# A change to a kernel

A Trainium2 kernel in Tile. Each change is traced through the code before it is run; then its result is given, and at the end why.

## The inputs

From the reference program:

~~~python
D_MODEL = 1024
BATCH = 1
SEQ = 512
DEPTH = 1
CHUNK = 64
SUB_CHUNK = 16
HG_DK = 128
HG_HEADS = D_MODEL // HG_DK
HG_DV = D_MODEL // HG_HEADS
HG_FD = HG_HEADS * HG_DK
HG_DI = HG_HEADS * HG_DV
LB_TAIL_LOGIT = 2.0
GM_BLOCK = 128
GM_WIDTH = D_MODEL
GM_GROUPS = 8
GM_CG = GM_WIDTH // GM_GROUPS
D_FF = -(-8 * D_MODEL // (3 * 256)) * 256
IN_WIDTH = 2 * HG_FD + 2 * HG_DI + 2 * GM_WIDTH + 2 * D_MODEL
IN_SPLITS = (HG_FD, 2 * HG_FD, 2 * HG_FD + HG_DI, 2 * HG_FD + 2 * HG_DI,
             2 * HG_FD + 2 * HG_DI + GM_WIDTH, 2 * HG_FD + 2 * HG_DI + 2 * GM_WIDTH,
             2 * HG_FD + 2 * HG_DI + 2 * GM_WIDTH + D_MODEL)
DEEPNORM_ALPHA = (2.0 * DEPTH) ** 0.25
DEEPNORM_BETA = (8.0 * DEPTH) ** -0.25
LN_EPS = 1e-5
RMS_EPS = 1e-6
kernel_name = "hybrid_hgrn2_gmlp_deepnorm_adaln_block"
_first_inputs = setup_inputs
_narrow_inputs = setup_inputs
~~~

The reference program's inputs, by name, type and shape:

~~~text
x: float32 [1, 512, 1024]
c: float32 [1, 1024]
w_ada: float32 [1, 1024, 6144]
b_ada: float32 [1, 6144]
w_in: float32 [1, 1024, 8192]
b_gate: float32 [1, 2, 1024]
hgrn_lb_logits: float32 [2, 1024]
hgrn_norm_w: float32 [1, 128]
w_proj_a: float32 [1, 1024, 1024]
gmlp_ln_w: float32 [1, 1024]
gmlp_ln_b: float32 [1, 1024]
gmlp_ws: float32 [1, 8, 128, 128]
gmlp_bs: float32 [1, 8, 128]
w_proj_b: float32 [1, 1024, 1024]
w_out: float32 [1, 1024, 1024]
ln1_w: float32 [1, 1024]
ln1_b: float32 [1, 1024]
w_ffn_in: float32 [1, 1024, 5632]
w_ffn_out: float32 [1, 2816, 1024]
ln2_w: float32 [1, 1024]
ln2_b: float32 [1, 1024]
~~~

## The kernel

This version passes the check below. Parts that the changes do not touch are left out, as marked.

~~~python
from contextlib import ExitStack
import concourse.bass as bass
import concourse.tile as tile
from concourse import mybir
from concourse.masks import make_identity
F32 = mybir.dt.float32
F32R = mybir.dt.float32r
U8 = mybir.dt.uint8
AF = mybir.ActivationFunctionType
OP = mybir.AluOpType
AX = mybir.AxisListType
PSUM = bass.MemoryType.PSUM
P = 128
T = 512
NT = T // P
D = 1024
KT = D // P
NH = 8
DFF = 2816
NF = DFF // P
ALPHA = 2.0 ** 0.25
LN_EPS = 1e-5
RMS_EPS = 1e-6
LNEXP = "natural_log_exp_and_others"
SUBS = [(0, 16), (16, 32), (48, 48), (96, 64)]
SK = 160
def f32(ap):
    return ap.bitcast(F32)
class Big:
    def __init__(self, pool, n, dtype, name, tag):
        self.u = []
        self.add(pool, n, dtype, name, tag)
    def add(self, pool, n, dtype, name, tag):
        for _ in range(n // 4):
            self.u.append(pool.tile([P, 4, 512], dtype, name=f"{name}{len(self.u)}", tag=tag))
    def __getitem__(self, j):
        return self.u[j // 4][:, j % 4, :]
def body(ctx, tc, x, c, w_ada, b_ada, w_in, b_gate, lb_logits, norm_w, w_proj_a, g_ln_w, g_ln_b,
         g_ws, g_bs, w_proj_b, w_out, ln1_w, ln1_b, w_ffn_in, w_ffn_out, ln2_w, ln2_b, out):
    nc = tc.nc
    x, out = x[0], out[0]
    w_ada, b_ada, w_in, b_gate, norm_w = w_ada[0], b_ada[0], w_in[0], b_gate[0], norm_w[0]
    w_proj_a, g_ln_w, g_ln_b, g_ws, g_bs = w_proj_a[0], g_ln_w[0], g_ln_b[0], g_ws[0], g_bs[0]
    w_proj_b, w_out, ln1_w, ln1_b = w_proj_b[0], w_out[0], ln1_w[0], ln1_b[0]
    w_ffn_in, w_ffn_out, ln2_w, ln2_b = w_ffn_in[0], w_ffn_out[0], ln2_w[0], ln2_b[0]
    V, A, G, PE = nc.vector, nc.scalar, nc.gpsimd, nc.tensor
    cst = ctx.enter_context(tc.tile_pool(name="cst", bufs=1))
    st2 = ctx.enter_context(tc.tile_pool(name="st2", bufs=3))
    st4 = ctx.enter_context(tc.tile_pool(name="st4", bufs=1))
    sm = ctx.enter_context(tc.tile_pool(name="sm", bufs=4))
    wp = ctx.enter_context(tc.tile_pool(name="wp", bufs=2))
    ua = ctx.enter_context(tc.tile_pool(name="ua", bufs=12))
    acc = ctx.enter_context(tc.tile_pool(name="acc", bufs=4, space=PSUM))
    side = ctx.enter_context(tc.tile_pool(name="side", bufs=4, space=PSUM))
    ctx.enter_context(tc.manual_schedule(engines={mybir.EngineType.PE, mybir.EngineType.SP}))
    def acc_ps():
        return acc.tile([P, 512], F32, name="acc")
    def side_ps():
        return side.tile([P, 512], F32, name="sps")
    def s2(name="s2"):
        return st2.tile([P, 512], F32, name=name, tag="s2")
    def bcast_rows(dst, src_row, n):
        nc.sync.dma_start(dst, bass.AP(tensor=src_row.tensor, offset=src_row.offset, ap=[[0, P], [1, n]]))
    clock = [0]
    queued = [0]
    pending = []
    def later(n, fn):
        queued[0] += 1
        pending.append((clock[0] + n, queued[0], fn))
    def tick():
        clock[0] += 1
        run_due()
    def run_due(everything=False):
        while True:
            due = [e for e in pending if everything or e[0] <= clock[0]]
            if not due:
                return
            e = min(due, key=lambda e: e[:2])
            pending.remove(e)
            e[2]()
    class Block:
        def __init__(self, srcs, nk=8, ncol=256, pool=None):
            self.srcs, self.nk, self.ncol, self.pool = srcs, nk, ncol, pool
            self.raw = self.hl = None
        def view(self, t):
            return t[:, 0:self.nk * self.ncol].rearrange("p (k c) -> p k c", k=self.nk)
        def load(self, nk=None):
            if self.raw is not None:
                return
            self.raw = self.view(wp.tile([P, 2048], F32, name="raw", tag="raw"))
            o = 0
            for s in self.srcs:
                n = s.shape[1]
                for k in range(0, self.nk, nk or self.nk):
                    m = nk or self.nk
                    nc.sync.dma_start(self.raw[:, k:k + m, o:o + n], s[k * P:(k + m) * P, :].rearrange("(k p) c -> p k c", p=P))
                o += n
        def split_part(self, k, n, eng=V):
            if self.hl is None:
                self.load()
                if self.pool is None:
                    self.hl = [self.view(wp.tile([P, 2048], F32R, name=m, tag=m)) for m in ("whi", "wlo")]
                else:
                    self.hl = [self.view(p.tile([P, 2048], F32R, name="wu", tag="u")) for p in self.pool()]
            hi, lo = self.hl
            A.activation(hi[:, k:k + n, :], self.raw[:, k:k + n, :], AF.Copy)
            eng.tensor_tensor(lo[:, k:k + n, :], self.raw[:, k:k + n, :], f32(hi[:, k:k + n, :]), OP.subtract)
        def split(self):
            if self.hl is None:
                n = self.nk // 2
                for k in (0, n):
                    self.split_part(k, n)
    blocks = []
    bpos = [0]
    def get(lag=1):
        n = bpos[0]
        bpos[0] += 1
        blocks[n].split()
        def ahead():
            if n + 1 < len(blocks):
                blocks[n + 1].split()
            if n + 2 < len(blocks):
                blocks[n + 2].load()
        later(lag, ahead) if lag else ahead()
        return blocks[n].hl
    def mm3(ps, ah, al, bh, bl, start, stop):
        PE.matmul(ps, ah, bh, start=start, stop=False)
        PE.matmul(ps, ah, bl, start=False, stop=False)
        PE.matmul(ps, al, bh, start=False, stop=stop)
    def gemm_w(ps, w, cl, ah, al, t0=0, t1=T):
        for k in range(KT):
            mm3(ps[:, t0:t1], w[0][:, k, cl], w[1][:, k, cl], ah[k][:, t0:t1], al[k][:, t0:t1], k == 0, k == KT - 1)
            if k % 4 == 3:
                tick()
    def gemm_t(ps, w, tt, ah, al, k0=0, k1=KT):
        s = slice(tt * P, tt * P + P)
        for k in range(k0, k1):
            mm3(ps, ah[k][:, s], al[k][:, s], w[0][:, k, :], w[1][:, k, :], k == 0, k == KT - 1)
        if k1 == KT:
            tick()
    SEC = {n: i * D for i, n in enumerate(["q", "f", "i", "g", "u", "v", "ga", "gb"])}
    NL = 6
    def wcols(wd, c0, n):
        return wd[:, c0:c0 + n]
    for k in range(0, KT, 2):
        blocks.append(Block([w_in[k * P:(k + 2) * P, SEC["u"]:SEC["u"] + NL * P]], 2, NL * P))
    blocks.append(Block([wcols(w_in, SEC["u"] + NL * P, 256)]))
    blocks += [Block([wcols(w_in, SEC["v"] + q * 256, 256)]) for q in range(4)]
    blocks += [Block([wcols(w_in, SEC["gb"] + q * 256, 256)]) for q in range(4)]
    blocks += [Block([wcols(w_proj_b, q * 256, 256)]) for q in range(4)]
    blocks += [Block([wcols(w_in, SEC["i"] + q * 256, 256)]) for q in range(4)]
    fqg = [wcols(w_in, SEC[s] + h * P, P) for h in range(NH) for s in "fqg"]
    blocks += [Block(fqg[2 * i:2 * i + 2]) for i in range(12)]
    blocks += [Block([wcols(w_in, SEC["ga"] + q * 256, 256)]) for q in range(4)]
    blocks += [Block([wcols(w_proj_a, q * 256, 256)]) for q in range(4)]
    blocks += [Block([wcols(w_out, q * 256, 256)], pool=(None if q == 1 else (lambda: (ub, ua)) if q == 3 else (lambda: (ub, ub)))) for q in range(4)]
    for j in range(NF // 2):
        blocks.append(Block([wcols(w_ffn_in, j * 256, 256)], pool=(lambda: (ub, ub)) if j == 1 else None))
        blocks.append(Block([wcols(w_ffn_in, DFF + j * 256, 256)]))
    KB = [(0, 4), (4, 4), (8, 4), (12, 2), (14, 4), (18, 4)]
    for hf in range(2):
        blocks += [Block([w_ffn_out[k0 * P:(k0 + n) * P, hf * 512:(hf + 1) * 512]], n, 512) for k0, n in KB]
    ident = cst.tile([P, P], F32, name="ident")
    make_identity(nc, ident)
    one = st2.tile([P, P], F32, name="one", tag="s2")
    V.memset(one, 1.0)
    ones_r = cst.tile([P, P], F32R, name="ones")
    V.tensor_copy(ones_r, one)
    ones = f32(ones_r)
    mhalf = cst.tile([P, 4], F32, name="mhalf")
    V.memset(mhalf, -0.5)
    cond = cst.tile([P, 8], F32, name="cond")
    nc.scalar.dma_start(cond, c[0].rearrange("(a p) -> p a", p=P))
    A.activation(cond, cond, AF.Silu)
    par = cst.tile([P, P], F32, name="par")
    bmod = cst.tile([P, 8, 2], F32, name="bmod")
    bmod2 = cst.tile([P, 8, 2], F32, name="bmod2")
    mod1 = cst.tile([P, 8, 2], F32, name="mod1")
    mod2 = cst.tile([P, 8, 2], F32, name="mod2")
    hbg = cst.tile([P, 17], F32, name="hbg")
    hnw = hbg[:, 16:17]
    prow = st2.tile([P, P], F32, name="prow", tag="s2")
    V.memset(prow, 0.0)
    R_ADA, R_BG, R_LB, R_NW = 0, 48, 64, 80
    nc.scalar.dma_start(prow[R_ADA:R_ADA + 48, :], b_ada.rearrange("(a b) -> a b", b=P))
    nc.scalar.dma_start(prow[R_BG:R_BG + 16, :], b_gate.rearrange("g (a b) -> (g a) b", b=P))
    nc.scalar.dma_start(prow[R_LB:R_LB + 16, :], lb_logits.rearrange("g (a b) -> (g a) b", b=P))
    nc.scalar.dma_start(prow[R_NW:R_NW + 1, :], norm_w.rearrange("(a b) -> a b", b=P))
    xt = [ua.tile([P, 2, D], F32, name=f"x{i}", tag="u") for i in range(2)]
    def xtile(tt):
        return xt[tt // 2][:, tt % 2, :]
    def load_x(tts):
        for tt in tts:
            nc.sync.dma_start(xtile(tt), x[tt * P:(tt + 1) * P, :])
    load_x((0, 1))
    def ln_stats(xa):
        st = sm.tile([P, 2, 6], F32, name="bst")
        for i in range(2):
            V.bn_stats(st[:, i, :], xa[:, i * 512:(i + 1) * 512])
        return ln_fin(st)[1]
    def ln_fin(st):
        mv = sm.tile([P, 2], F32, name="mv")
        V.bn_aggr(mv, st)
        rn = sm.tile([P, 2], F32, name="rn")
        V.tensor_scalar(rn[:, 0:1], mv[:, 1:2], LN_EPS, None, op0=OP.add)
        G.tensor_tensor(rn[:, 0:1], rn[:, 0:1], mhalf[:, 0:1], OP.pow)
        V.scalar_tensor_tensor(rn[:, 1:2], mv[:, 0:1], -1.0, rn[:, 0:1], op0=OP.mult, op1=OP.mult)
        return mv, rn
    def affine(xa, mv, rn, wb):
        V.scalar_tensor_tensor(xa, xa, mv[:, 0:1], wb[:, 0, :], op0=OP.subtract, op1=OP.mult)
        V.scalar_tensor_tensor(xa, xa, rn[:, 0:1], wb[:, 1, :], op0=OP.mult, op1=OP.add)
    def normalise(dst, src, rn):
        A.activation(dst, src, AF.Identity, bias=rn[:, 1:2], scale=rn[:, 0:1])
    def ada_load(src):
        n = src.shape[1]
        raw = []
        for h in range(2):
            r = ua.tile([P, 4, 512], F32, name="ada", tag="u")
            for i in range(n):
                nc.sync.dma_start(r[:, :, i * 512 // n:(i + 1) * 512 // n],
                                  src[512 * h:512 * h + 512, i, :].rearrange("(k p) c -> p k c", p=P))
            raw.append(r)
        return raw
    def ada_acc(src, run=True):
        raw = ada_load(src)
        a = sm.tile([P, 512], F32, name="adaacc", tag="adaacc", bufs=2)
        def step(k, act=None):
            r = raw[k // 4][:, k % 4, :]
            if act is not None:
                A.activation(act, r, AF.Copy, scale=cond[:, k:k + 1])
            elif k:
                V.scalar_tensor_tensor(a, r, cond[:, k:k + 1], a, op0=OP.mult, op1=OP.add)
            else:
                V.tensor_scalar(a, r, cond[:, k:k + 1], None, op0=OP.mult)
        if not run:
            return a, step
        for k in range(8):
            step(k)
        return a, None
    def ada_cols(k, m, b, s0, run=True):
        src = w_ada[:, s0 * D:(s0 + 2) * D].rearrange("r (s c) -> r s c", s=2)[:, :, k * P:(k + 2) * P]
        a, step = ada_acc(src, run)
        def fin(parts=None, b=b, js=(0, 1)):
            ps = side_ps().rearrange("p (o c) -> p o c", c=P)
            parts = parts or [a]
            for o, (j, i) in enumerate((j, i) for j in js for i in range(2)):
                for n, s in enumerate(parts):
                    PE.matmul(ps[:, o, :], s[:, i * 256 + j * P:i * 256 + (j + 1) * P], ones, start=n == 0, stop=n == len(parts) - 1)
            ks = slice(k + js[0], k + js[-1] + 1)
            V.tensor_tensor(m[:, ks, :], ps[:, 0:2 * len(js), 0].rearrange("p (k s) -> p k s", s=2), b[:, ks, :], OP.add)
        return fin if run else (fin, step)
    def ada_row(s0, q, g):
        a, _ = ada_acc(w_ada[:, s0 * D + q * 512:s0 * D + (q + 1) * 512].rearrange("r (s c) -> r s c", s=1))
        hi = sm.tile([P, 512], F32R, name="adahi", tag="adaacc", bufs=2)
        lo = sm.tile([P, 512], F32R, name="adalo", tag="adalo", bufs=1)
        split_act(a, hi, lo)
        def fin():
            ps = side_ps()
            PE.matmul(ps, ones_r, hi, start=True, stop=False)
            PE.matmul(ps, ones_r, lo, start=False, stop=True)
            V.tensor_tensor(g[:, q * 512:(q + 1) * 512], g[:, q * 512:(q + 1) * 512], ps, OP.add)
        return fin
    def split_act(src, hi, lo):
        A.activation(hi, src, AF.Copy)
        V.tensor_tensor(lo, src, f32(hi), OP.subtract)
    uh = Big(ua, 8, F32R, "uh", "u")
    ul = Big(ua, 8, F32R, "ul", "u")
    es_b = ExitStack()
    ub = es_b.enter_context(tc.tile_pool(name="ub", bufs=5))
    gu = Big(ub, 8, F32, "gu", "u")
    lacc = [acc_ps() if j < 4 else side_ps() for j in range(NL)]
    tps = {}
    def warm(n):
        for _ in range(n):
            PE.matmul(lacc[NL - 1][:, 0:P], ones, ones, start=True, stop=True)
    def x_transpose(k, idle=()):
        tps[k] = side_ps()
        for tt in range(NT):
            if idle:
                warm(idle[tt])
            PE.transpose(tps[k][:, tt * P:(tt + 1) * P], xtile(tt)[:, k * P:(k + 1) * P], ident)
    def modulate(k):
        uf = s2("uf")
        A.activation(uf, tps[k], AF.Identity, bias=mod1[:, k, 0:1], scale=mod1[:, k, 1:2])
        A.activation(uh[k], uf, AF.Copy)
        V.tensor_tensor(ul[k], uf, f32(uh[k]), OP.subtract)
    def lead(k, w, half):
        js = [(lacc[j], slice(j * P, (j + 1) * P)) for j in range(half * NL // 2, (half + 1) * NL // 2)]
        wh, wl = w[0][:, k % 2, :], w[1][:, k % 2, :]
        for ps, cl in js:
            PE.matmul(ps, wh[:, cl], uh[k], start=k == 0, stop=False)
            PE.matmul(ps, wl[:, cl], uh[k], start=False, stop=False)
        for ps, cl in js:
            PE.matmul(ps, wh[:, cl], ul[k], start=False, stop=k == KT - 1)
    with tc.manual_schedule(engines={mybir.EngineType.DVE, mybir.EngineType.Activation, mybir.EngineType.Pool}):
        sts, mvs, rns = {}, {}, {}
        def x_stats(tt):
            sts[tt] = sm.tile([P, 2, 6], F32, name="bst")
            mvs[tt] = sm.tile([P, 2], F32, name="mv")
            rns[tt] = sm.tile([P, 2], F32, name="rn")
            for i in range(2):
                V.bn_stats(sts[tt][:, i, :], xtile(tt)[:, i * 512:(i + 1) * 512])
            V.bn_aggr(mvs[tt], sts[tt])
            V.tensor_scalar(rns[tt][:, 0:1], mvs[tt][:, 1:2], LN_EPS, None, op0=OP.add)
            V.tensor_scalar(rns[tt][:, 1:2], mvs[tt][:, 0:1], -1.0, None, op0=OP.mult)
            G.tensor_tensor(rns[tt][:, 0:1], rns[tt][:, 0:1], mhalf[:, 0:1], OP.pow)
            G.tensor_tensor(rns[tt][:, 1:2], rns[tt][:, 1:2], rns[tt][:, 0:1], OP.mult)
        def x_norm(tt):
            normalise(xtile(tt), xtile(tt), rns[tt])
        load_x((2, 3))
        ada = [ada_cols(0, mod1, bmod, 0, False)]
# ... lines 312 to 318 left out
        for tt in range(NT):
# ... lines 320 to 327 left out
        G.tensor_scalar(hbg[:, 16:17], par[:, R_NW:R_NW + 1], 0.5, None, op0=OP.mult)
        def steps(p, k0, k1):
            for k in range(k0, k1):
                ada[p][1](k)
        fin, step = ada[0]
        prod = [s2("prod") for _ in range(2)]
# ... lines 334 to 338 left out
        fin(prod, js=(0,))
# ... lines 340 to 342 left out
        fin(prod, js=(1,))
# ... lines 344 to 377 left out
        bpos[0] = KT // 2
    for j in range(NL):
        A.activation(gu[j], lacc[j], AF.Gelu)
    gate1 = st4.tile([P, D], F32, name="gate1", tag="gate")
    ada_jobs = [lambda k=k: ada_cols(k, mod2, bmod2, 3) for k in range(0, 8, 2)]
    ada_jobs += [lambda q=q: ada_row(2, q, gate1) for q in range(2)]
    def ada_next():
        if ada_jobs:
            later(4, ada_jobs.pop(0)())
    def zw(n, evac, ah=None, al=None, j0=0):
        for j in range(j0, j0 + n, 2):
            w = get()
            for i in range(2):
                ps = acc_ps()
                gemm_w(ps, w, slice(i * P, (i + 1) * P), ah or uh, al or ul)
                evac(j + i, ps)
    def zt(evac):
        for q in range(4):
            w = get()
            ada_next()
            for h in range(2):
                ps = acc_ps().rearrange("p (a b) -> p a b", a=2)
                for t in range(2):
                    gemm_t(ps[:, t, :], w, 2 * h + t, uh, ul)
                evac(h, q, ps)
    lnp = ua.tile([P, 2, D], F32, name="glnp", tag="u")
    bcast_rows(lnp[:, 0, :], g_ln_w, D)
    bcast_rows(lnp[:, 1, :], g_ln_b, D)
    bw = ua.tile([P, 2, D], F32, name="bw", tag="u")
    bsb = bw[:, 0, :].rearrange("p (g t) -> p g t", g=8)
    wT = bw[:, 1, :].rearrange("p (g t) -> p g t", g=8)
    bcast_rows(bw[:, 0, :], g_bs.rearrange("g t -> (g t)"), D)
    wst = st4.tile([P, 8, P], F32, name="wst", tag="s4")
    nc.sync.dma_start(wst, g_ws.rearrange("g t s -> t g s"))
    V.memset(wst[0:64, :, 64:128], 0.0)
    bcast_rows(gate1, b_ada[2 * D:3 * D], D)
    def w_transpose():
        for h in range(2):
            ps = side_ps()
            for g in range(4):
                PE.transpose(ps[:, g * P:(g + 1) * P], wst[:, 4 * h + g, :], ident)
            V.tensor_copy(wT[:, 4 * h:4 * h + 4, :], ps.rearrange("p (g t) -> p g t", g=4))
    zw(8 - NL, lambda j, ps: A.activation(gu[j], ps, AF.Gelu), j0=NL)
    later(8, w_transpose)
    gv = [ub.tile([P, 2, D], F32, name=f"gv{i}", tag="u") for i in range(2)]
    zt(lambda h, q, ps: A.activation(gv[h][:, :, q * 256:(q + 1) * 256], ps, AF.Gelu))
    for tt in range(NT):
        va = gv[tt // 2][:, tt % 2, :]
        bst = sm.tile([P, 2, 6], F32, name="bst")
# ... lines 427 to 432 left out
    def spatial(g):
        ps = side_ps()
        for n in range(NT):
            PE.matmul(ps[:, n * P:(n + 1) * P], gv[n // 2][:, n % 2, g * P:(g + 1) * P], wT[:, g, :], start=True, stop=True)
        sv = s2("sv")
        V.tensor_tensor(sv.rearrange("p (n t) -> p n t", n=NT), ps.rearrange("p (n t) -> p n t", n=NT),
                        bsb[:, g:g + 1, :].to_broadcast([P, NT, P]), OP.add)
        V.tensor_tensor(sv, sv, gu[g], OP.mult)
        split_act(sv, gmh[g], gml[g])
# ... lines 442 to 445 left out
    def ev_b(j, ps):
        V.scalar_tensor_tensor(gb[j], gb[j], 1.0, ps, op0=OP.add, op1=OP.mult)
# ... lines 448 to 451 left out
    vi = [ua.tile([P, 2, D], F32, name=f"vi{i}", tag="u") for i in range(2)]
# ... lines 453 to 455 left out
    V.tensor_scalar(gate1, gate1, 0.5, None, op0=OP.mult)
    es_b.close()
    es_b = ExitStack()
    ub = es_b.enter_context(tc.tile_pool(name="ubh", bufs=1))
    ogh = Big(ua, 8, F32R, "ogh", "u")
    ogl = Big(ua, 8, F32R, "ogl", "u")
    lbc = cst.tile([P, 4, 8], F32, name="lbc")
    l01 = cst.tile([P, 5, 8], F32, name="l01")
    la, lbb = par[:, R_LB:R_LB + 8], par[:, R_LB + 8:R_LB + 16]
    tc.keep_in_program_order(V.tensor_tensor(l01[:, 0, :], la, lbb, OP.max))
    V.tensor_tensor(l01[:, 1, :], la, l01[:, 0, :], OP.subtract)
    V.tensor_tensor(l01[:, 2, :], lbb, l01[:, 0, :], OP.subtract)
    tc.keep_in_program_order(A.activation(l01[:, 1:3, :], l01[:, 1:3, :], AF.Exp))
    V.tensor_tensor(l01[:, 3, :], l01[:, 1, :], l01[:, 2, :], OP.add)
    V.reciprocal(l01[:, 4, :], l01[:, 3, :])
    V.tensor_tensor(lbc[:, 3, :], l01[:, 1, :], l01[:, 4, :], OP.mult)
    V.tensor_scalar(lbc[:, 0, :], lbc[:, 3, :], -0.5, 0.5, op0=OP.mult, op1=OP.add)
    V.tensor_tensor(lbc[:, 1, :], lbc[:, 0, :], lbc[:, 3, :], OP.add)
    V.tensor_scalar(lbc[:, 2, :], lbc[:, 0, :], -1.0, None, op0=OP.mult)
    seg = ub.tile([P, T], F32, name="seg")
    V.memset(seg, 1.0)
    V.memset(seg.rearrange("p (c t) -> p c t", t=64)[:, :, 0:1], 0.0)
    mask = ub.tile([P, SK], U8, name="mask")
    io = st2.tile([P, 64], F32, name="io", tag="s2")
    pi = cst.tile([P, 8], F32, name="pi")
    tc.keep_in_program_order(G.iota(io, pattern=[[1, 64]], base=0, channel_multiplier=0, allow_small_or_imprecise_dtypes=True))
    tc.keep_in_program_order(G.iota(pi[:, 0:1], pattern=[[0, 1]], base=0, channel_multiplier=1, allow_small_or_imprecise_dtypes=True))
    G.tensor_scalar(pi[:, 1:2], pi[:, 0:1], 64.0, -64.0, op0=OP.is_ge, op1=OP.mult)
    G.tensor_tensor(pi[:, 1:2], pi[:, 0:1], pi[:, 1:2], OP.add)
    for i in range(4):
        G.tensor_scalar(pi[:, 2:3], pi[:, 1:2], 16.0 * i, None, op0=OP.is_ge)
        G.tensor_scalar(pi[:, 3:4], pi[:, 1:2], 16.0 * (i + 1), None, op0=OP.is_lt)
        G.tensor_tensor(pi[:, 4 + i:5 + i], pi[:, 2:3], pi[:, 3:4], OP.mult)
    for i, (o, n) in enumerate(SUBS):
        V.tensor_scalar(mask[:, o:o + n], io[:, 0:n], pi[:, 1:2], pi[:, 4 + i:5 + i], op0=OP.is_le, op1=OP.mult)
    pc = ub.tile([P, NT, 64], F32, name="pc")
    pf = ub.tile([P, NT, P], F32, name="pf")
    V.memset(pc, 0.0)
    V.memset(pf, 0.0)
    def chunks(ap, n=64):
        return ap.rearrange("p (c t) -> p c t", t=n)
    def pair(ap):
        return ap.rearrange("p (t s c) -> p t s c", s=2, c=64)
    hs = [dict() for _ in range(NH)]
    def ut(d, n, bufs=1, shape=(P, T)):
        d[n] = ub.tile(list(shape), F32, name=n, tag=n, bufs=bufs)
        return d[n]
    def forget(h, ps):
        d = hs[h]
        th = s2("th")
        A.activation(th, ps, AF.Tanh, scale=0.5)
        lf = ut(d, "lf")
        A.activation(lf, th, AF.Ln, bias=lbc[:, 1, h:h + 1], scale=lbc[:, 0, h:h + 1])
        k = ut(d, "k")
        V.tensor_scalar(k, th, lbc[:, 2, h:h + 1], lbc[:, 0, h:h + 1], op0=OP.mult, op1=OP.add)
        C = ut(d, "C")
        V.tensor_tensor_scan(C, seg, lf, 0.0, OP.mult, OP.add)
        Cc = chunks(C)
        ref = sm.tile([P, 32], F32, name="ref", tag="ref", bufs=2)
# ... lines 515 to 530 left out
        dec = sm.tile([P, 8], F32, name="dec", tag="dec", bufs=2)
        V.tensor_copy(dec, chunks(e2)[:, :, 63])
        d["dv"] = dv = dec.rearrange("p (t s) -> p t s", s=2)
        d["dd"] = dd = sm.tile([P, 4], F32, name="dd", tag="dd", bufs=2)
# ... lines 535 to 538 left out
    def query(h, ps):
        d = hs[h]
        q = s2("q")
        A.activation(q, ps, AF.Tanh, scale=0.5)
        V.scalar_tensor_tensor(q, q, 1.0, ps, op0=OP.add, op1=OP.mult)
        V.tensor_tensor(d["qs"], d["qs"], q, OP.mult)
        q3 = ut(d, "q3", 1, (P, NT, 3, 64))
        V.tensor_tensor(q3[:, :, 0::2, :], pair(d["e2"]), pair(q), OP.mult)
        V.tensor_tensor(q3[:, 1:, 1, :], q3[:, 1:, 2, :], d["dv"][:, 1:, 0:1].to_broadcast([P, 3, 64]), OP.mult)
    def ogate(h, ps):
        g = ut(hs[h], "g", 2)
        A.activation(g, ps, AF.Tanh, scale=0.5)
        V.scalar_tensor_tensor(g, g, 1.0, ps, op0=OP.add, op1=OP.mult)
# ... lines 552 to 569 left out
    def key_transpose(h):
        d = hs[h]
        ktp = side_ps().rearrange("p (t s) -> p t s", t=4)
        for t in range(3):
            PE.transpose(ktp[:, t, :], d["k3"][:, t, 1:3, :].rearrange("p a b -> p (a b)"), ident)
        d["kd"] = s2("kd").rearrange("p (t s) -> p t s", t=4)
        A.activation(d["kd"][:, 0:3, :], ktp[:, 0:3, :], AF.Copy)
    def score_transpose(h):
        d = hs[h]
        ptp = side_ps().rearrange("p (t s) -> p t s", t=4)
        for t in range(NT):
            PE.transpose(ptp[:, t, :], pf[:, t, :], ident)
        d["pt"] = ut(d, "pt").rearrange("p (t s) -> p t s", t=4)
        A.activation(d["pt"], ptp, AF.Copy)
    def vh(h, t):
        return vi[t // 2][:, t % 2, h * P:(h + 1) * P]
    def state(h):
        d = hs[h]
        ups = side_ps().rearrange("p (t s) -> p t s", t=4)
        S = ut(d, "S", 1, (P, 3, P))
        for t in range(3):
            PE.matmul(ups[:, t, :], d["kd"][:, t, :], vh(h, t), start=True, stop=True)
        V.tensor_copy(S[:, 0, :], ups[:, 0, :])
        for t in range(1, 3):
            V.scalar_tensor_tensor(S[:, t, :], S[:, t - 1, :], d["dd"][:, t:t + 1], ups[:, t, :], op0=OP.mult, op1=OP.add)
    def read(h):
# ... lines 596 to 604 left out
        ss = sm.tile([P, 4], F32, name="ss", tag="ss", bufs=2)
# ... lines 606 to 609 left out
        V.tensor_tensor(d["on"], ops, ss[:, :, None].to_broadcast([P, 4, P]), OP.mult)
    def gated(h):
        d = hs[h]
        otp = side_ps()
        for t in range(NT):
            PE.transpose(otp[:, t * P:(t + 1) * P], d["on"][:, t, :], ident)
        V.scalar_tensor_tensor(d["g"], otp, hnw, d["g"], op0=OP.mult, op1=OP.mult)
        split_act(d["g"], ogh[h], ogl[h])
    LAGS = ((3, key_transpose), (4, scores), (4, state), (6, score_transpose), (8, read), (12, gated))
    w = None
    for i in range(3 * NH):
        h = i // 3
        if i % 2 == 0:
            w = get()
        ps = acc_ps()
        gemm_w(ps, w, slice((i % 2) * P, (i % 2 + 1) * P), uh, ul)
        (forget, query, ogate)[i % 3](h, ps)
        if i % 3 == 1:
            for n, fn in LAGS:
                later(n - (2 if n > 9 and h == NH - 1 else 0), lambda h=h, fn=fn: fn(h))
    def ev_ga(j, ps):
        A.activation(ga[j], ps, AF.Tanh, bias=hbg[:, j:j + 1], scale=0.5)
    ga = Big(ua, 4, F32, "ga", "u")
    zw(4, ev_ga)
    run_due(True)
    es_b.close()
    es_b = ExitStack()
    ub = es_b.enter_context(tc.tile_pool(name="ubf", bufs=5))
    ga.add(ub, 4, F32, "ga", "u")
    zw(4, ev_ga, j0=4)
    mh = Big(ua, 8, F32R, "mh", "u")
    ml = Big(ua, 8, F32R, "ml", "u")
    def ev_a(j, ps):
        V.scalar_tensor_tensor(ga[j], ga[j], 1.0, ps, op0=OP.add, op1=OP.mult)
        V.tensor_tensor(ga[j], ga[j], mb[j], OP.add)
        split_act(ga[j], mh[j], ml[j])
    zw(8, ev_a, ogh, ogl)
    h1 = [ua.tile([P, 2, D], F32, name=f"h1{i}", tag="u") for i in range(2)]
    def h1t(tt):
        return h1[tt // 2][:, tt % 2, :]
    for tt in range(NT):
        nc.sync.dma_start(h1t(tt), x[tt * P:(tt + 1) * P, :])
    l1 = ua.tile([P, 2, D], F32, name="l1p", tag="u")
    bcast_rows(l1[:, 0, :], ln1_w, D)
    bcast_rows(l1[:, 1, :], ln1_b, D)
    wo = [get() for q in range(4)]
    u2h = Big(ua, 8, F32R, "u2h", "u")
    u2l = Big(ua, 8, F32R, "u2l", "u")
    def modulate2(tt, un):
        for hf in range(2):
            tp = side_ps().rearrange("p (k t) -> p k t", k=4)
            uf = s2("uf2").rearrange("p (k t) -> p k t", k=4)
            for k in range(4):
                kk = 4 * hf + k
                PE.transpose(tp[:, k, :], un[:, kk * P:(kk + 1) * P], ident)
            for k in range(4):
                kk = 4 * hf + k
                if hf and tt == NT - 1:
                    V.tensor_scalar(uf[:, k, :], tp[:, k, :], mod2[:, kk, 1:2], mod2[:, kk, 0:1], op0=OP.mult, op1=OP.add)
                else:
                    A.activation(uf[:, k, :], tp[:, k, :], AF.Identity, bias=mod2[:, kk, 0:1], scale=mod2[:, kk, 1:2])
            ts = slice(tt * P, (tt + 1) * P)
            A.activation(u2h.u[hf][:, :, ts], uf, AF.Copy)
            V.tensor_tensor(u2l.u[hf][:, :, ts], uf, f32(u2h.u[hf][:, :, ts]), OP.subtract)
    head = [acc_ps().rearrange("p (a b) -> p a b", a=2) for _ in range(2)]
    for k in ((0, KT - 1), (KT - 1, KT)):
        for tt in range(2):
            gemm_t(head[tt][:, 0, :], wo[0], tt, mh, ml, *k)
    mlag = [5, 5, 7, 10]
    for tt in range(NT):
        ht = h1t(tt)
        bst = sm.tile([P, 2, 6], F32, name="bst")
        for hf in range(2):
            first = hf == 0 and tt < 2
            ps = head[tt] if first else acc_ps().rearrange("p (a b) -> p a b", a=2)
            for i in range(first, 2):
                gemm_t(ps[:, i, :], wo[2 * hf + i], tt, mh, ml)
            sl = slice(hf * 512, (hf + 1) * 512)
            t1 = s2("t1")
            V.tensor_tensor(t1, ps.rearrange("p a b -> p (a b)"), gate1[:, sl], OP.mult)
            V.scalar_tensor_tensor(ht[:, sl], ht[:, sl], ALPHA, t1, op0=OP.mult, op1=OP.add)
            V.bn_stats(bst[:, hf, :], ht[:, sl])
        mv, rn = ln_fin(bst)
        affine(ht, mv, rn, l1)
        un = st4.tile([P, D], F32, name="un", tag="s4")
        rn = ln_stats(ht)
        for hf in range(2):
            sl = slice(hf * 512, (hf + 1) * 512)
            if hf and tt == NT - 1:
                V.tensor_scalar(un[:, sl], ht[:, sl], rn[:, 0:1], rn[:, 1:2], op0=OP.mult, op1=OP.add)
            else:
                normalise(un[:, sl], ht[:, sl], rn)
        later(mlag[tt], lambda tt=tt, un=un: modulate2(tt, un))
    hid = []
    gate2 = None
    for j in range(NF // 2):
        u = (ua if j >= 5 else ub).tile([P, 4, 512], F32R, name=f"hid{j}", tag="u")
        hid.append(u)
        wa, wb = wa1 if j == 1 else get(), get()
        if 2 <= j < 4:
            if j == 2:
                gate2 = st4.tile([P, D], F32, name="gate2", tag="gate")
                bcast_rows(gate2, b_ada[5 * D:6 * D], D)
            later(8, ada_row(5, j - 2, gate2))
        if j == 0:
            wa1 = get()
            p1 = [side_ps() for _ in range(2)]
            p0 = [acc_ps() for _ in range(4)]
            for t0, t1 in ((0, 256), (256, 512)):
                for w, ps in ((wa, p0[0:2]), (wb, p0[2:4]), (wa1, p1)):
                    for i in range(2):
                        gemm_w(ps[i], w, slice(i * P, (i + 1) * P), u2h, u2l, t0, t1)
                if not t0:
                    run_due(True)
        for i in range(2):
            cl = slice(i * P, (i + 1) * P)
            pa = p0[i] if j == 0 else p1[i] if j == 1 else acc_ps()
            pb = p0[2 + i] if j == 0 else acc_ps()
            if j > 1:
                gemm_w(pa, wa, cl, u2h, u2l)
            if j:
                gemm_w(pb, wb, cl, u2h, u2l)
            sa = s2("sa")
            A.activation(sa, pa, AF.Silu)
            V.tensor_tensor(sa, pb, sa, OP.mult)
            split_act(sa, u[:, i, :], u[:, 2 + i, :])
    run_due(True)
    l2 = ua.tile([P, 2, D], F32, name="l2p", tag="u")
    bcast_rows(l2[:, 0, :], ln2_w, D)
    bcast_rows(l2[:, 1, :], ln2_b, D)
    stf = [sm.tile([P, 2, 6], F32, name=f"stf{tt}", bufs=1) for tt in range(NT)]
    def ffn_mm(ps, w, k0, n, tt, cl=slice(0, 512)):
        s = slice(tt * P, (tt + 1) * P)
        for k in range(n):
            kk = k0 + k
            u = hid[kk // 2]
            mm3(ps[:, cl], u[:, kk % 2, s], u[:, 2 + kk % 2, s], w[0][:, k, cl], w[1][:, k, cl], kk == 0, kk == NF - 1)
    def tail(hf, tt, ps):
        ht = h1t(tt)
        sl = slice(hf * 512, (hf + 1) * 512)
        t1 = s2("t1")
        V.tensor_tensor(t1, ps, gate2[:, sl], OP.mult)
        V.scalar_tensor_tensor(ht[:, sl], ht[:, sl], ALPHA, t1, op0=OP.mult, op1=OP.add)
        V.bn_stats(stf[tt][:, hf, :], ht[:, sl])
        if hf == 1:
            mv, rn = ln_fin(stf[tt])
            for i in range(2):
                s = slice(i * 512, (i + 1) * 512)
                affine(ht[:, s], mv, rn, l2[:, :, s])
                nc.sync.dma_start(out[tt * P:(tt + 1) * P, s], ht[:, s])
    for hf in range(2):
        ps = [acc_ps() for _ in range(NT)]
        nb = len(KB) - 2
        for k0, n in KB[:nb]:
            w = get()
            for tt in range(NT):
                ffn_mm(ps[tt], w, k0, n, tt)
        ws = [get(), get()]
        for tt in range(NT):
            for (k0, n), w in zip(KB[nb:], ws):
                ffn_mm(ps[tt], w, k0, n, tt)
            tail(hf, tt, ps[tt])
    es_b.close()
_INS = ["x", "c", "w_ada", "b_ada", "w_in", "b_gate", "hgrn_lb_logits", "hgrn_norm_w", "w_proj_a",
        "gmlp_ln_w", "gmlp_ln_b", "gmlp_ws", "gmlp_bs", "w_proj_b", "w_out", "ln1_w", "ln1_b",
        "w_ffn_in", "w_ffn_out", "ln2_w", "ln2_b"]
_OUTS = [((1, 512, 1024), "float32")]
def kernel(**inputs):
# ... lines 778 to 782 left out
    for name in _INS:
        a = _np.ascontiguousarray(inputs[name])
        arrays[f"in_{name}_dram"] = a
        args.append(nc.dram_tensor(f"in_{name}_dram", a.shape, mybir.dt.from_np(a.dtype), kind="ExternalInput").ap())
    for i, (shape, dtype) in enumerate(_OUTS):
        dt = mybir.dt.from_np(_np.dtype(dtype))
        args.append(nc.dram_tensor(f"out_{i}_dram", shape, dt, kind="ExternalOutput").ap())
# ... lines 790 to 794 left out
~~~

## The check

Each version is built for the chip and then run in the instruction-level simulator with its race detector on. The run must end, and the outputs must be finite and agree with the reference within bounds. A version can fail by a data race, a semaphore race, a deadlock, NaN or inf, wrong values, a read of memory that it has not written, or a refusal by the build. The simulator fills memory that was never written with NaN and refuses most reads of bytes that still belong to an earlier tile. Tile gives a tile its slot at its first write; tiles of one tag take their slots in the order in which the code first writes them, while other ready work may be reordered; a deadlock over slots is found when the kernel is built.

## Change 1, to the kernel above

~~~diff
--- before.py
+++ after.py
@@ -154,12 +154,7 @@
     blocks += [Block([wcols(w_in, SEC["ga"] + q * 256, 256)]) for q in range(4)]
     blocks += [Block([wcols(w_proj_a, q * 256, 256)]) for q in range(4)]
     blocks += [Block([wcols(w_out, q * 256, 256)], pool=(None if q == 1 else (lambda: (ub, ua)) if q == 3 else (lambda: (ub, ub)))) for q in range(4)]
-    for j in range(NF // 2):
-        blocks.append(Block([wcols(w_ffn_in, j * 256, 256)], pool=(lambda: (ub, ub)) if j == 1 else None))
-        blocks.append(Block([wcols(w_ffn_in, DFF + j * 256, 256)]))
-    KB = [(0, 4), (4, 4), (8, 4), (12, 2), (14, 4), (18, 4)]
-    for hf in range(2):
-        blocks += [Block([w_ffn_out[k0 * P:(k0 + n) * P, hf * 512:(hf + 1) * 512]], n, 512) for k0, n in KB]
+    KB = [(0, 4), (4, 4), (8, 4), (20, 2), (12, 4), (16, 4)]
     ident = cst.tile([P, P], F32, name="ident")
     make_identity(nc, ident)
     one = st2.tile([P, P], F32, name="one", tag="s2")
@@ -653,24 +648,57 @@
     bcast_rows(l1[:, 0, :], ln1_w, D)
     bcast_rows(l1[:, 1, :], ln1_b, D)
     wo = [get() for q in range(4)]
-    u2h = Big(ua, 8, F32R, "u2h", "u")
-    u2l = Big(ua, 8, F32R, "u2l", "u")
+    NG = NF // 2
+    raws = {}
+    def ffn_load(*names):
+        for n in names:
+            g = int(n[1:])
+            home = n in ("a0", "a1") or g >= 3 and g % 2
+            raws[n] = (wp.tile([P, 2048], F32, name="raw", tag="raw") if home else
+                       ua.tile([P, 2048], F32, name="rawu", tag="u")).rearrange("p (k c) -> p k c", k=8)
+            c0 = g * 256 + (DFF if n[0] == "b" else 0)
+            nc.sync.dma_start(raws[n], wcols(w_ffn_in, c0, 256).rearrange("(k p) c -> p k c", p=P))
+    ffn_load("a0", "a1")
+    ufh = [ua.tile([P, 8, 256], F32, name=f"ufh{i}", tag="u") for i in range(2)]
+    left = {}
+    def left_tile(pool, n):
+        left[n] = pool.tile([P, 2, 4, 256], F32R, name=f"left{n}", tag="u")
+    def left_split(n, src, ts):
+        split_act(src, left[n][:, 0, :, ts], left[n][:, 1, :, ts])
     def modulate2(tt, un):
+        h, ts = tt // 2, slice(tt % 2 * P, (tt % 2 + 1) * P)
         for hf in range(2):
             tp = side_ps().rearrange("p (k t) -> p k t", k=4)
-            uf = s2("uf2").rearrange("p (k t) -> p k t", k=4)
             for k in range(4):
                 kk = 4 * hf + k
                 PE.transpose(tp[:, k, :], un[:, kk * P:(kk + 1) * P], ident)
             for k in range(4):
                 kk = 4 * hf + k
+                dst = ufh[h][:, kk, ts]
                 if hf and tt == NT - 1:
-                    V.tensor_scalar(uf[:, k, :], tp[:, k, :], mod2[:, kk, 1:2], mod2[:, kk, 0:1], op0=OP.mult, op1=OP.add)
+                    V.tensor_scalar(dst, tp[:, k, :], mod2[:, kk, 1:2], mod2[:, kk, 0:1], op0=OP.mult, op1=OP.add)
                 else:
-                    A.activation(uf[:, k, :], tp[:, k, :], AF.Identity, bias=mod2[:, kk, 0:1], scale=mod2[:, kk, 1:2])
-            ts = slice(tt * P, (tt + 1) * P)
-            A.activation(u2h.u[hf][:, :, ts], uf, AF.Copy)
-            V.tensor_tensor(u2l.u[hf][:, :, ts], uf, f32(u2h.u[hf][:, :, ts]), OP.subtract)
+                    A.activation(dst, tp[:, k, :], AF.Identity, bias=mod2[:, kk, 0:1], scale=mod2[:, kk, 1:2])
+            if not h:
+                if tt == 0:
+                    left_tile(ua, 1 + hf)
+                left_split(1 + hf, ufh[0][:, 4 * hf:4 * hf + 4, ts], ts)
+        if h:
+            a11, a12 = ufh[0][:, 0:4, ts], ufh[0][:, 4:8, ts]
+            a21, a22 = ufh[1][:, 0:4, ts], ufh[1][:, 4:8, ts]
+            if tt == 2:
+                for n in (6, 7, 5, 4, 3):
+                    left_tile(ub, n)
+            s1 = s2("s1").rearrange("p (k t) -> p k t", k=4)
+            V.tensor_tensor(s1, a21, a22, OP.subtract)
+            V.tensor_tensor(a21, a11, a21, OP.subtract)
+            V.tensor_tensor(a11, s1, a11, OP.subtract)
+            left_split(6, a11, ts)
+            left_split(7, a21, ts)
+            left_split(5, s1, ts)
+            left_split(4, a22, ts)
+            V.tensor_tensor(a12, a12, a11, OP.add)
+            left_split(3, a12, ts)
     head = [acc_ps().rearrange("p (a b) -> p a b", a=2) for _ in range(2)]
     for k in ((0, KT - 1), (KT - 1, KT)):
         for tt in range(2):
@@ -700,50 +728,129 @@
             else:
                 normalise(un[:, sl], ht[:, sl], rn)
         later(mlag[tt], lambda tt=tt, un=un: modulate2(tt, un))
-    hid = []
-    gate2 = None
-    for j in range(NF // 2):
-        u = (ua if j >= 5 else ub).tile([P, 4, 512], F32R, name=f"hid{j}", tag="u")
-        hid.append(u)
-        wa, wb = wa1 if j == 1 else get(), get()
-        if 2 <= j < 4:
-            if j == 2:
-                gate2 = st4.tile([P, D], F32, name="gate2", tag="gate")
-                bcast_rows(gate2, b_ada[5 * D:6 * D], D)
-            later(8, ada_row(5, j - 2, gate2))
-        if j == 0:
-            wa1 = get()
-            p1 = [side_ps() for _ in range(2)]
-            p0 = [acc_ps() for _ in range(4)]
-            for t0, t1 in ((0, 256), (256, 512)):
-                for w, ps in ((wa, p0[0:2]), (wb, p0[2:4]), (wa1, p1)):
-                    for i in range(2):
-                        gemm_w(ps[i], w, slice(i * P, (i + 1) * P), u2h, u2l, t0, t1)
-                if not t0:
-                    run_due(True)
+    t2s = {}
+    def sums(g, which, eng):
+        ra, rb = raws[f"a{g}"], raws[f"b{g}"]
+        if which == 1:
+            eng.tensor_tensor(ra[:, 0:4], ra[:, 0:4], rb[:, 0:4], OP.add)
+        elif which == 2:
+            t2s[g] = st4.tile([P, 4, 256], F32, name="t2", tag="s4")
+            eng.tensor_tensor(t2s[g], ra[:, 0:4], rb[:, 4:8], OP.add)
+        elif which == 3:
+            eng.tensor_tensor(rb[:, 0:4], rb[:, 0:4], rb[:, 4:8], OP.add)
+        else:
+            eng.tensor_tensor(ra[:, 4:8], ra[:, 4:8], t2s[g], OP.add)
+    prods = {}
+    nprod = [0]
+    def wsplit(g, n):
+        src = {1: ("a", 0), 2: ("a", 4), 3: ("b", 4), 4: ("a", 4), 5: ("a", 0), 7: ("b", 0)}
+        s = t2s[g] if n == 6 else raws[src[n][0] + str(g)][:, src[n][1]:src[n][1] + 4]
+        t = wp.tile([P, 2, 4, 256], F32R, name="prod", tag=("whi", "wlo")[nprod[0] % 2])
+        nprod[0] += 1
+        split_act(s, t[:, 0], t[:, 1])
+        prods[g, n] = t
+    banks = {}
+    def product(g, n):
+        w, a = prods.pop((g, n)), left[n]
+        name = {1: "z", 2: "z", 6: "x", 7: "x", 4: "x", 5: "y", 3: "y"}[n]
+        first, last = n in (1, 6, 5), n in (2, 4, 3)
+        if first:
+            banks[g, name] = (side_ps() if name == "y" else acc_ps()).rearrange("p (a t) -> p a t", a=2)
+        ps = banks[g, name]
         for i in range(2):
             cl = slice(i * P, (i + 1) * P)
-            pa = p0[i] if j == 0 else p1[i] if j == 1 else acc_ps()
-            pb = p0[2 + i] if j == 0 else acc_ps()
-            if j > 1:
-                gemm_w(pa, wa, cl, u2h, u2l)
-            if j:
-                gemm_w(pb, wb, cl, u2h, u2l)
-            sa = s2("sa")
-            A.activation(sa, pa, AF.Silu)
-            V.tensor_tensor(sa, pb, sa, OP.mult)
-            split_act(sa, u[:, i, :], u[:, 2 + i, :])
+            for k in range(4):
+                for wi, ai in ((0, 0), (1, 0), (0, 1)):
+                    st = (i, k, wi, ai)
+                    PE.matmul(ps[:, i, :], w[:, wi, k, cl], a[:, ai, k, :], start=first and st == (0, 0, 0, 0),
+                              stop=last and st == (1, 3, 0, 1), skip_group_check=True)
+            tick()
+    hid = []
+    part = {}
+    def half(g, h):
+        return hid[g // 2][:, g % 2 * 2:g % 2 * 2 + 2, h * 256:(h + 1) * 256]
+    def wide(t):
+        return t.rearrange("p (a t) -> p a t", a=2)
+    def collect(g, n):
+        d = part.setdefault(g, {})
+        ps = {k: banks.get((g, k)) for k in "xyz"}
+        if n == 1:
+            d["p1"] = wide(s2("p1"))
+            A.activation(d["p1"], ps["z"], AF.Copy)
+        elif n == 6:
+            d["v6"] = wide(s2("v6"))
+            V.tensor_tensor(d["v6"], ps["x"], d["p1"], OP.add)
+        elif n == 2:
+            d["sa"] = wide(sm.tile([P, 512], F32, name="sa1", tag="adalo", bufs=1))
+            A.activation(d["sa"], ps["z"], AF.Silu)
+        elif n == 7:
+            d["v67"] = wide(sm.tile([P, 512], F32, name="v67", tag="adaacc", bufs=2))
+            V.tensor_tensor(d["v67"], ps["x"], d["p1"], OP.add)
+        elif n == 5:
+            V.tensor_tensor(d["v67"], ps["y"], d["v67"], OP.subtract)
+        elif n == 4:
+            V.tensor_tensor(d["p1"], ps["x"], d["p1"], OP.add)
+            A.activation(d["p1"], d["p1"], AF.Silu)
+            if g % 2 == 0:
+                hid.append(ua.tile([P, 4, 512], F32, name=f"hid{g // 2}", tag="u"))
+            V.tensor_tensor(half(g, 1), d["p1"], d["v67"], OP.mult)
+        else:
+            V.tensor_tensor(d["v6"], ps["y"], d["v6"], OP.subtract)
+            V.tensor_tensor(half(g, 0), d["sa"], d["v6"], OP.mult)
+    order = [(0, 1), (1, 1), (0, 2), (2, 1), (1, 2), (2, 2), (0, 6), (1, 6), (0, 7), (0, 5), (1, 7), (0, 4), (0, 3),
+             (1, 5), (1, 4), (2, 6), (1, 3), (2, 7), (3, 1), (2, 5), (2, 4), (2, 3)]
+    for g in range(3, NG):
+        order += [(g, n) for n in ((6, 2, 7, 5, 1, 4, 3) if g + 1 < NG else (6, 2, 7, 5, 4, 3))]
+        if g + 1 < NG:
+            order[-3] = (g + 1, 1)
+    ffn_load("a2", "b0", "b1", "b2")
+    loaded = 2
+    eng = {g: V if g == 0 else G for g in range(NG)}
+    made = [0]
+    def prepare(upto):
+        while made[0] < min(upto, len(order)):
+            g, n = order[made[0]]
+            made[0] += 1
+            if n == 6:
+                if g < 3:
+                    sums(g, 1, eng[g])
+                    sums(g, 2, eng[g])
+            if n == 7:
+                sums(g, 3, eng[g])
+            if n == 4:
+                sums(g, 4, eng[g])
+            wsplit(g, n)
+            if n == 1 and g >= 3:
+                sums(g, 1, eng[g])
+                sums(g, 2, eng[g])
+    for i, (g, n) in enumerate(order):
+        prepare(i + 4)
+        if n == (6 if g > 2 else 5) and g >= 2 and loaded + 1 < NG or (g, n) == (1, 6):
+            loaded += 1
+            ffn_load(f"a{loaded}", f"b{loaded}")
+        product(g, n)
+        collect(g, n)
     run_due(True)
-    l2 = ua.tile([P, 2, D], F32, name="l2p", tag="u")
-    bcast_rows(l2[:, 0, :], ln2_w, D)
-    bcast_rows(l2[:, 1, :], ln2_b, D)
+    for hf in range(2):
+        for k0, n in KB:
+            blocks.append(Block([w_ffn_out[k0 * P:(k0 + n) * P, hf * 512:(hf + 1) * 512]], n, 512))
+    blocks[bpos[0]].load()
+    blocks[bpos[0] + 1].load()
+    gate2 = st4.tile([P, D], F32, name="gate2", tag="gate")
+    bcast_rows(gate2, b_ada[5 * D:6 * D], D)
+    hsp = {}
+    def hid_split(j):
+        n = min(4, NF - 4 * j)
+        hsp[j] = [p.tile([P, 4, 512], F32R, name="hs", tag="u") for p in ((ub, ub) if j < 2 else (ua, ub) if j == 2 else (ua, ua))]
+        for i in range(0, n, 2):
+            split_act(hid[j][:, i:i + 2], hsp[j][0][:, i:i + 2], hsp[j][1][:, i:i + 2])
     stf = [sm.tile([P, 2, 6], F32, name=f"stf{tt}", bufs=1) for tt in range(NT)]
     def ffn_mm(ps, w, k0, n, tt, cl=slice(0, 512)):
         s = slice(tt * P, (tt + 1) * P)
         for k in range(n):
             kk = k0 + k
-            u = hid[kk // 2]
-            mm3(ps[:, cl], u[:, kk % 2, s], u[:, 2 + kk % 2, s], w[0][:, k, cl], w[1][:, k, cl], kk == 0, kk == NF - 1)
+            uh_, ul_ = hsp[kk // 4]
+            mm3(ps[:, cl], uh_[:, kk % 4, s], ul_[:, kk % 4, s], w[0][:, k, cl], w[1][:, k, cl], kk == 0, kk == KB[-1][0] + KB[-1][1] - 1)
     def tail(hf, tt, ps):
         ht = h1t(tt)
         sl = slice(hf * 512, (hf + 1) * 512)
@@ -757,14 +864,27 @@
                 s = slice(i * 512, (i + 1) * 512)
                 affine(ht[:, s], mv, rn, l2[:, :, s])
                 nc.sync.dma_start(out[tt * P:(tt + 1) * P, s], ht[:, s])
+    hid_split(0)
     for hf in range(2):
+        if hf:
+            l2 = ua.tile([P, 2, D], F32, name="l2p", tag="u")
+            bcast_rows(l2[:, 0, :], ln2_w, D)
+            bcast_rows(l2[:, 1, :], ln2_b, D)
         ps = [acc_ps() for _ in range(NT)]
         nb = len(KB) - 2
-        for k0, n in KB[:nb]:
+        fin = None
+        for i, (k0, n) in enumerate(KB[:nb]):
             w = get()
+            if hf == 0:
+                hid_split(KB[i + 1][0] // 4)
+                if fin:
+                    fin()
+                fin = ada_row(5, i - 1, gate2) if i in (1, 2) else None
             for tt in range(NT):
                 ffn_mm(ps[tt], w, k0, n, tt)
         ws = [get(), get()]
+        if hf == 0:
+            hid_split(KB[-1][0] // 4)
         for tt in range(NT):
             for (k0, n), w in zip(KB[nb:], ws):
                 ffn_mm(ps[tt], w, k0, n, tt)
~~~

### Trace

1. Hunks in order.
   - Hunk 1 drops the w_ffn_in and w_ffn_out blocks from `blocks` and sets `KB` to `(0,4),(4,4),(8,4),(20,2),(12,4),(16,4)`.
   - Hunk 2 replaces `u2h/u2l` by `ufh` (2 tiles, `ua`), `left` 1 and 2 (`ua`), `left` 3 to 7 (`ub`), raw loads in `wp` or `ua`, and an `s1` tile of tag `s2`.
   - Hunk 3 replaces the FFN-in GEMMs by seven products per group. It uses `t2` (tag `s4`), `prod` (tags `whi`/`wlo`), banks z and x in `acc`, bank y in `side`, and `p1` and `v6` (tag `s2`). `sa1` takes tag `adalo` and `v67` takes `adaacc`. `hid` moves to `ua`, followed by `hid_split`.
   - Hunk 4 moves the `l2` load, the hid splits and `ada_row(5, ...)` into the FFN-out loop.

2. Hunk 1, indices. The blocks end at w_out, so the pending `ahead` calls stop at `if n + 1 < len(blocks)`. After the four `wo` gets `bpos[0]` equals `len(blocks)`, so `blocks[bpos[0]].load()` finds the first appended w_ffn_out block. The sequence starts at kk = 0 and ends at 19, and the new stop term is 16+4-1 = 19. Splits: hid 0 before the loop, then `KB[i+1][0] // 4` = 1, 2, 5, 3 for i = 0..3, then 4 before the last blocks. Every `hsp[kk // 4]` exists at its use.

3. Algebra. Let A be the token/K halves and B the weights (B11 = a[0:4], B12 = b[0:4], B21 = a[4:8], B22 = b[4:8]). The lefts are 6 = A21-A22-A11, 7 = A11-A21, 5 = A21-A22, 4 = A22, 3 = A12+A21-A22-A11. The rights are 6 = B11+B12+B22, 7 = B12+B22, 5 = B11+B12, 4 = the sum of all four, 3 = B22.
   - Bank z gives P1+P2 = C11.
   - `v6` = P5+P3-P6-P1 = A11·B12 + A12·B22.
   - `v67` = P5-P6-P7-P1 = A21·B12 + A22·B22.
   - `p1` = P1+P6+P7+P4 = A21·B11 + A22·B21.

   The values are right. For g = 3 on, `order[-3] = (g + 1, 1)` gives each later group its product 1.

4. PSUM bits. `start` is set only at (i,k,wi,ai) = (0,0,0,0). Per the Trainium skill's PSUM page, that clears the bits of the whole bank over the written quadrants, so the i = 1 columns find clear bits and overwrite. Reads in mid-group (`p1` from z, `v6` from x) are allowed there when synchronised. No fault in the values.

5. When do the two late `modulate2` calls run? Each w_out token tile from tt = 2 on makes 4 ticks. `mlag = [5, 5, 7, 10]`: `modulate2(2)` is due 4 + 3 ticks after its request, so at FFN tick 3. `modulate2(3)` is due at FFN tick 10. `product` ticks once per i: order index 0 has ticks 1,2; index 1 has 3,4; index 2 has 5,6; index 3 has 7,8; index 4 has 9,10. So `modulate2(2)` is issued inside product (1,1), and `modulate2(3)` at the end of product (1,2), index 4.

6. `st4` has bufs=1, and `t2s[0]` is made in `prepare(7)` at i = 3, before `modulate2(3)` reads `un`. Does that hang? Its first PE reader is (0,6), index 6, while the transposes of `un` stand at index 4. The `t2` write can wait. `t2s[1]` waits for `sums(0, 4)`, which needs only `t2s[0]` and the split of (0,2). DVE and Pool are outside manual order here, so that ready work may go first. It closes.

7. `ua` has 12 slots. When `a2` is loaded the live tiles are mh 2, ml 2, h1 2, l1, wo3's low part, ufh0, left 1 and 2: 11, so `a2` takes the last one. The next three wait for w_out matmuls already ahead on PE. Around (8,4): h1 2, left 2, hid 4, a8/b8, a10/b10 = 12, and `hid4` waits for a8, whose last reader `wsplit(8,4)` feeds the product already issued. The five `ub` lefts take slots after all w_out matmuls. It closes.

8. `acc` has 4 slots and `adalo` 1. `sa` of g = 1 waits for (0,3), so z1 stays held. At (1,6) the live banks are z1, z2, x0, x1: exactly four. It fits.

9. Tag `s2` next: `st2 = ctx.enter_context(tc.tile_pool(name="st2", bufs=3))`, unchanged by the diff. Lifetimes: `d["p1"] = wide(s2("p1"))` is written at (g,1) and last read at (g,4), in `A.activation(d["p1"], ...)` and the `half(g, 1)` multiply. First writes of the tag by code order:
   - (0,1), index 0: p1(0), first slot.
   - tick 3: s1 of tt = 2, second slot.
   - (1,1), index 1: p1(1), third slot.
   - (2,1), index 3: p1(2). It waits for s1 of tt = 2, released once its splits and subtractions end, and takes that slot.
   - tick 10, index 4: `s1 = s2("s1")` of tt = 3.

   At this point p1(0), p1(1) and p1(2) hold all three slots.

10. Can any of them be released before that `s1`? p1(0) goes after `collect(0, 4)`, index 11. That needs product (0,4) on PE. PE is under `manual_schedule` for the whole kernel, so (0,4) stands behind product (0,6), index 6. Product (0,6) reads `a[:, ai, k, :]`, all 256 tokens of `left[6]`. Tokens 128:256 come from `left_split(6, a11, ts)` with tt = 3, where `V.tensor_tensor(a11, s1, a11, OP.subtract)` needs this `s1`. So `s1` waits for p1(0), p1(0) for (0,4), (0,4) for (0,6), and (0,6) for `s1`. p1(1) and p1(2) are freed at indices 14 and 20, behind the same product. The cycle is closed.

11. Could reordering escape, with `s1` taking a slot before p1(2)? Tiles of one tag are first written in code order, and `collect(2, 1)` is coded before tick 10. Even without that rule a second cycle stands. `v6` of g = 0 is a fourth `s2` tile beside three live p1 tiles. It must read bank x after P6 and before product (0,7) accumulates into the same bank. Product (0,7) would wait for that read, the read for a slot, and the slot for (0,4), which comes after (0,7) on PE. No DVE or ACT order breaks this.

12. Remaining places, briefly. `v67` in `adaacc` (2 slots): g = 2 writes at index 17, after (0,4) released the first. `raw` in `wp`: a3 and b3 wait for a0 and a1, which need no later SP load. In the FFN-out loop `ada_row` finds free `ua` slots. The Pool sums touch SBUF only. No pool gains slots or larger tiles in the printed lines, so space gives no earlier refusal.

13. Weighing. The algebra, indices, bank bits and the other tags hold. The `s2` tag needs more than its three slots while three p1 tiles wait for products that depend on a fourth tile. The omitted lines of `body` lie before this point, and none of the omitted lines changes `bufs=3`. The forecast is a slot deadlock, certain on every schedule and expected to be found when the kernel is built.

Verdict before the run: it deadlocks (chance of passing: 4 in 100).

### Result

The version deadlocked.

~~~text
DeadlockException: Deadlock detected!
Tile raw_5351 (needed by I-5352, InstDMACopy from kernel.py::660) is waiting for a slot of tag 'raw' (without tag= or offset=, a tile's tag is its name) of pool 'wp' (bufs=2); all of that tag's slots are held by raw_4485, raw_4487.
Tile sa1_5285 (needed by I-5286, InstActivation from kernel.py::785) is waiting for a slot of tag 'adalo' of pool 'sm' (bufs=1); all of that tag's slots are held by sa1_5187.
Tile prod_5348 (needed by I-5349, InstActivation from kernel.py::259) is waiting for a slot of tag 'whi' of pool 'wp' (bufs=2); all of that tag's slots are held by prod_5192, prod_5288.
Tile s1_5270 (needed by I-5271, InstTensorTensor from kernel.py::693) is waiting for a slot of tag 's2' of pool 'st2' (bufs=3); all of that tag's slots are held by p1_5090, p1_5158, p1_5220.
Tile prod_5383 (needed by I-5384, InstActivation from kernel.py::259) is waiting for a slot of tag 'wlo' of pool 'wp' (bufs=2); all of that tag's slots are held by prod_5225, prod_5317.
If the tiles on a line above must be live at the same time, raise bufs= for their tag or give some of them another tag.
  line 910, in kernel: with tile.TileContext(nc) as tc, ExitStack() as ctx:
~~~

## Trying a fix

Steps 9 and 10 found it: `s1_5270` waits on `s2`, `bufs=3`, held by `p1_5090`, `p1_5158`, `p1_5220`. Step 11 adds that `v6` has the same fault; five product tiles overlap at (1,6). The idle 4 KiB `gate` slot supplies two places without space.

~~~diff
--- before.py
+++ after.py
@@ -662,4 +662,5 @@
     ufh = [ua.tile([P, 8, 256], F32, name=f"ufh{i}", tag="u") for i in range(2)]
     left = {}
+    spare = []
     def left_tile(pool, n):
         left[n] = pool.tile([P, 2, 4, 256], F32R, name=f"left{n}", tag="u")
@@ -688,7 +689,8 @@
             a21, a22 = ufh[1][:, 0:4, ts], ufh[1][:, 4:8, ts]
             if tt == 2:
+                spare.append(st4.tile([P, 2, 512], F32, name="spare", tag="gate"))
                 for n in (6, 7, 5, 4, 3):
                     left_tile(ub, n)
-            s1 = s2("s1").rearrange("p (k t) -> p k t", k=4)
+            s1 = spare[0][:, tt - 2, :].rearrange("p (k t) -> p k t", k=4)
             V.tensor_tensor(s1, a21, a22, OP.subtract)
             V.tensor_tensor(a21, a11, a21, OP.subtract)
@@ -779,5 +781,5 @@
             A.activation(d["p1"], ps["z"], AF.Copy)
         elif n == 6:
-            d["v6"] = wide(s2("v6"))
+            d["v6"] = wide(spare[0][:, g, :] if g < 2 else s2("v6"))
             V.tensor_tensor(d["v6"], ps["x"], d["p1"], OP.add)
         elif n == 2:
~~~

Only p1 of groups 0 to 2 then compete for `s2`; from (2,6) on, at most three of its tiles overlap. `spare` follows the last read of `gate1`, and `gate2` comes after the product loop. Each half serves one `s1`, then one `v6`, ordered by the tracked accesses. No byte is added. The single slots of `adalo` and `s4` rely on reordering, and a hidden numeric or slot fault is the remaining risk. Chance of passing: 77 in 100.

The patched version passed the check.

The run confirms that three `s2` slots suffice once both `s1` tiles and `v6` of groups 0 and 1 use `spare`, and that the build and simulator pass; the patched version was not run on a chip. The patch cures the fault and keeps the product order. `s1` for tt = 2 now waits for the last read of `gate1`. The moves of `s1` and `v6` were not tested apart.

## Why change 1 failed

The rule is in the check: a tile gets its slot at its first write, and tiles of one tag are first written in code order. A slot may therefore not wait for a release that needs the waiting tile's own result; PE's manual order fixes that dependence here. Before the change, `s2` held only short-lived temporaries at this point (`uf2`, `t1`, `sa`), none of which had to outlast a later product.

On a chip. The build stops while the instructions are being ordered, so no program exists and nothing reaches a chip.

The trace in hindsight. Steps 9 and 10 decided it, and they hold: the three live `p1` tiles are released at indices 11, 14 and 20, and the fourth tile is needed at tick 10.

Step 11's second cycle, with `v6`, is not in the message, since the build stopped earlier. The code supports it, and the patched version gives `v6` of groups 0 and 1 their own places, so no run shows that cycle alone.

The patched version leaves the algebra, bank bits, `KB`, `order` and the 12 `ua` slots of steps 2 to 7 as the change wrote them, and it passes, which supports those steps. So does the single `adalo` slot of step 8. The decision did not rest on left-out lines.

To carry over. When a change keeps a result of each group in a temporary tag across several products, count that tag's live tiles in code order, including helpers deferred by ticks, and check whether a release that the waiting tile needs depends, through data or through an engine's order (here PE's manual order), on work that the waiting tile must feed.
